# A change to a kernel

A Trainium2 kernel in Tile. Each change is traced through the code before it is run; then its result is given, and at the end why.

## The inputs

From the reference program:

~~~python
D_MODEL = 2048
BATCH = 1
SEQ = 512
DEPTH = 1
DEC_BATCH = 1
DEC_SEQ = 256
PAST_LEN = 128
MIX_WIDTH = D_MODEL
ATTN_HEAD_DIM = 128
ATTN_WIDTH = MIX_WIDTH // 2
ATTN_HEADS = ATTN_WIDTH // ATTN_HEAD_DIM
DILATED_PATTERNS = ((128, 1), (512, 4), (2048, 16))
ATTN_BLOCK = 64
DN_KEY_DIM = 128
DN_VAL_DIM = 128
DN_VAL_WIDTH = MIX_WIDTH - ATTN_WIDTH
DN_HEADS = DN_VAL_WIDTH // DN_VAL_DIM
DN_KEY_WIDTH = DN_HEADS * DN_KEY_DIM
DN_CONV_CH = 2 * DN_KEY_WIDTH + DN_VAL_WIDTH
CONV_WIDTH = 5
CHUNK = 64
N_DIR = 2
PROJ_SIZES = (ATTN_WIDTH, ATTN_WIDTH, ATTN_WIDTH, ATTN_WIDTH,
              DN_KEY_WIDTH, DN_KEY_WIDTH, DN_VAL_WIDTH, DN_VAL_WIDTH,
              N_DIR * DN_HEADS, N_DIR * DN_HEADS)
PROJ_WIDTH = sum(PROJ_SIZES)
NORM_EPS = 1e-6
NEG_BIG = -1e30
kernel_name = 'hybrid_dilated_attn_gated_deltanet_encoder'
_drawn_inputs = setup_inputs
def setup_inputs(seed: int = 0) -> dict:
    key = jax.random.key(seed)
    ks = jax.random.split(key, 11)
    f32 = jnp.float32
    x_prompt = jax.random.normal(ks[0], (BATCH, SEQ, D_MODEL), f32)
    x_sample = jax.random.normal(ks[1], (DEC_BATCH, DEC_SEQ, D_MODEL), f32)
    norm_in_gain = 1.0 + 0.02 * jax.random.normal(ks[2], (DEPTH, D_MODEL), f32)
    w_in = jax.random.normal(ks[3], (DEPTH, D_MODEL, PROJ_WIDTH), f32) * (D_MODEL ** -0.5)
    conv_w = jax.random.normal(ks[4], (DEPTH, CONV_WIDTH, DN_CONV_CH), f32) * (CONV_WIDTH ** -0.5)
    a_log = jnp.log(jax.random.uniform(ks[5], (DEPTH, N_DIR, DN_HEADS), f32, minval=1.0, maxval=16.0))
    dt = jnp.exp(jax.random.uniform(ks[6], (DEPTH, N_DIR, DN_HEADS), f32,
                                    minval=float(np.log(1e-3)), maxval=float(np.log(1e-1))))
    dt_bias = dt + jnp.log(-jnp.expm1(-dt))
    delta_norm_gain = 1.0 + 0.02 * jax.random.normal(ks[7], (DEPTH, DN_VAL_DIM), f32)
    w_out = jax.random.normal(ks[8], (DEPTH, MIX_WIDTH, D_MODEL), f32) * (MIX_WIDTH ** -0.5)
    final_norm_gain = 1.0 + 0.02 * jax.random.normal(ks[9], (D_MODEL,), f32)
    return {'x_prompt': x_prompt, 'x_sample': x_sample, 'norm_in_gain': norm_in_gain, 'w_in': w_in,
            'conv_w': conv_w, 'a_log': a_log, 'dt_bias': dt_bias, 'delta_norm_gain': delta_norm_gain,
            'w_out': w_out, 'final_norm_gain': final_norm_gain}
def setup_inputs(seed=0):
    import zlib
    import numpy as np
    out = dict(_drawn_inputs(seed))
    spreads = {}
    factors = {'norm_in_gain': 4.217, 'delta_norm_gain': 6.963, 'final_norm_gain': 2.786}
    for name, (base, spread) in spreads.items():
        noise = np.random.default_rng([zlib.crc32(name.encode()), seed]).standard_normal(out[name].shape)
        drawn = base * np.exp(spread * noise) if base else spread * noise
        out[name] = jnp.asarray(drawn.astype(out[name].dtype))
    for name, factor in factors.items():
        out[name] = (out[name] * factor).astype(out[name].dtype)
    return out
~~~

## The kernel

This version passes the check below. Parts that the changes do not touch are left out, as marked.

~~~python
import numpy as np
import concourse.bass as bass
import concourse.tile as tile
from concourse import mybir
F32 = mybir.dt.float32
F32R = mybir.dt.float32r
AF = mybir.ActivationFunctionType
ALU = mybir.AluOpType
AX = mybir.AxisListType
PSUM = bass.MemoryType.PSUM
WPRI = 1500
WBUF = (2, 4)
SUB = lambda nc: nc.vector
P = 128
D = 2048
NK = 16
T = 768
TP, TS = 512, 256
NT = T // P
HALF = T // 2
NH = 8
EPS = 1e-6
DK_SCALE = 128.0 ** -0.5
C_ID, C_GT, C_LT, C_LE, C_GE, C_ONE, C_NF, C_NB = [i * P for i in range(8)]
def constants():
    m = np.arange(P)[:, None]
    i = np.arange(P)[None, :]
    f = np.float32
    neg = f(-1e30)
    return np.concatenate([
        (m == i), (m > i), (m < i), (m <= i), (m >= i), np.ones((P, P)),
        np.where(i < m, neg, 0), np.where(i > m, neg, 0),
    ], axis=1).astype(f)
def bias_tables():
    delta = np.arange(896)[None, :] - 384 - np.arange(P)[:, None]
    a = np.abs(delta)
    cnt = sum(((a % d == 0) & (a <= 64 * d)).astype(np.int64) for d in (1, 4, 16))
    lncnt = np.where(cnt > 0, np.log(np.maximum(cnt, 1)), -1e30)
    return np.stack([lncnt - 2.0 ** -(h + 1) * a for h in range(NH)]).astype(np.float32)
MARK=[]
def MK(label,i):
    MARK.append((label,getattr(i,"name",None) or i.ins.name))
    return i
def encoder_kernel(tc, xT, wt, wab, wo, convw, gain, dngain, fgain, alog, dtb, cst, tabs, yT, dbg=None):
    nc = tc.nc
    V, A, G, PE, SY = nc.vector, nc.scalar, nc.gpsimd, nc.tensor, nc.sync
    dbg = dbg or {}
    mixD = tc.dram_tile([NK, P, T], F32, name="mixD")
    with (
        tc.tile_pool(name="cp", bufs=1) as cp,
        tc.tile_pool(name="xp", bufs=1) as xp,
        tc.tile_pool(name="wp", bufs=1) as wp,
        tc.tile_pool(name="pm", bufs=4, space=PSUM) as pm,
        tc.tile_pool(name="pd", bufs=4, space=PSUM) as pd,
    ):
        def side_ps(name):
            return pd.tile([P, 512], F32, tag="sd", name=name)
        def const(c, n, name, dt=F32):
            t = cp.tile([P, n], F32, name=name)
            SY.dma_start(t, cst[:, c:c + n])
            return t
        g_in = cp.tile([P, NK], F32, name="g_in")
        SY.dma_start(g_in, gain)
        def wsplit(src, name):
            with tc.high_priority(offset=WPRI):
                ws = wp.tile([P, 512], F32, tag="wst", name="st" + name, bufs=WBUF[0])
                SY.dma_start(ws, src)
                r = []
                for j in (0, 1):
                    c = slice(256 * j, 256 * j + 256)
                    hi = wp.tile([P, 256], F32R, tag="whi", name=f"hi{name}{j}", bufs=WBUF[1])
                    A.copy(hi, ws[:, c])
                    lo = wp.tile([P, 256], F32R, tag="wlo", name=f"lo{name}{j}", bufs=WBUF[1])
                    V.tensor_tensor(out=lo, in0=ws[:, c], in1=hi.bitcast(F32), op=ALU.subtract)
                    r.append((hi, lo))
            return r
        xh, xl = [None] * NK, [None] * NK
        def xtiles(k, what):
            xh[k] = xp.tile([P, T], F32R, tag=f"xh{k}", name=f"xh_{what}{k}")
            xl[k] = xp.tile([P, T], F32R, tag=f"xl{k}", name=f"xl_{what}{k}")
        def kstep(ps, hi, lo, c0, m, k, first, last):
            for h in (0, 1):
                PE.matmul(ps[h][:m, :HALF], hi[:, c0:c0 + m], xh[k][:, h * HALF:(h + 1) * HALF], start=first, stop=False)
            for h in (0, 1):
                PE.matmul(ps[h][:m, :HALF], hi[:, c0:c0 + m], xl[k][:, h * HALF:(h + 1) * HALF], start=False, stop=False)
            for h in (0, 1):
                PE.matmul(ps[h][:m, :HALF], lo[:, c0:c0 + m], xh[k][:, h * HALF:(h + 1) * HALF], start=False, stop=last)
        def acc_pair(name):
            return [pm.tile([P, 512], F32, tag="mm", name=f"mm{name}_{h}") for h in (0, 1)]
        rB = cp.tile([P, T], F32, name="rB")
        eps_t = cp.tile([P, 1], F32, name="eps_t")
        V.memset(eps_t, EPS)
        def rms_rows(acc, out, ones):
            for h in (0, 1):
                s = slice(h * HALF, (h + 1) * HALF)
                pr = side_ps(f"rms{h}")
                PE.matmul(pr[:, :HALF], ones, acc[:, s], start=True, stop=True)
                A.activation(out[:, s], pr[:, :HALF], AF.Ln, bias=eps_t, scale=1.0 / D)
            A.activation(out, out, AF.Exp, scale=-0.5)
        with tc.tile_pool(name="sp", bufs=1) as sp:
            KB = 256
            TAGS = dict(f768=(3 * KB, 2), kq=(6 * KB, 2), AT=(6 * KB, 1), intra=(6 * KB, 2), XT=(6 * KB, 1), DN=(896, 1),
                        PB=(4 * KB, 1), PBT=(4 * KB, 1), dec=(2 * KB, 1), ktok=(3 * KB, 2), vtok=(3 * KB, 2),
                        oacc=(3 * KB, 1), cacc=(T + 4, 1), tmp=(256, 1), T3=(384, 1))
            def st(tag, shape, name, dt=F32):
                n, bufs = TAGS[tag]
                t = sp.tile([P, n], dt, tag=tag, name=name, bufs=bufs)
                w = int(np.prod(shape))
                v = t[:, :w]
                if len(shape) == 2:
                    v = v.rearrange("p (a b) -> p a b", a=shape[0])
                elif len(shape) == 3:
                    v = v.rearrange("p (a b c) -> p a b c", a=shape[0], b=shape[1])
                return v
            def f768(name):
                return st("f768", (T,), name)
            ps_k0 = acc_pair("k0")
            ps_ab = [side_ps("ab0"), side_ps("ab1")]
            xacc = f768("xacc")
            spots = ("AT", "intra", "XT", "kq", "kq", "oacc", "ktok", "vtok")
            hab = None
            for k in range(NK):
                xst = st(spots[k % 8], (T,), f"xst{k}")
                SY.dma_start(xst, xT[k])
                if k == 0:
                    wst = st("dec", (512,), "wab")
                    SY.dma_start(wst, wab)
                    hab = [st("PB", (512,), "habh", F32R), st("PBT", (512,), "habl", F32R)]
                    A.copy(hab[0], wst)
                    V.tensor_tensor(out=hab[1], in0=wst, in1=hab[0].bitcast(F32), op=ALU.subtract)
                if k % 4 == 0:
                    hk = wsplit(wt[40][:, k * P:(k + 4) * P], f"k0_{k}")
                xtiles(k, "x")
                A.mul(xh[k], xst, g_in[:, k:k + 1])
                V.scalar_tensor_tensor(out=xl[k], in0=xst, scalar=g_in[:, k:k + 1], in1=xh[k].bitcast(F32),
                                       op0=ALU.mult, op1=ALU.subtract)
                if k == 0:
# ... lines 138 to 141 left out
                kstep(ps_k0, *hk[k % 4 // 2], (k % 2) * P, P, k, k == 0, k == NK - 1)
                kstep(ps_ab, *hab, k * 32, 32, k, k == 0, k == NK - 1)
            ident = const(C_ID, P, "ident")
            mgl = st("oacc", (2, P), "mgl")
# ... lines 146 to 150 left out
            cw = cp.tile([P, 24, 5], F32, name="cw")
            SY.dma_start(cw, convw)
            dng = cp.tile([P, 1], F32, name="dng")
            SY.dma_start(dng, dngain)
            L_r, id_r = [], None
            for nm, m in (("gt", m_gt), ("lt", m_lt)):
                t = cp.tile([P, P], F32R, name="r_" + nm)
                A.copy(t, m)
                L_r.append(t)
            id_r = cp.tile([P, P], F32R, name="id_r")
            A.copy(id_r, ident)
            negm = cp.tile([P, 2, P], F32R, name="negm")
# ... lines 163 to 167 left out
            SH = [P, 2, NT, NH]
            def gt(name, dt=F32, shape=SH):
                return cp.tile(shape, dt, name=name)
            scr = st("AT", (6, 2 * NT * NH), "scr")
            def gtmp(j):
                return scr[:, j].rearrange("p (d t h) -> p d t h", d=2, t=NT)
            abs_ = f768("abs_")
            for h in (0, 1):
                s = slice(h * HALF, (h + 1) * HALF)
                V.tensor_tensor(out=abs_[:32, s], in0=ps_ab[h][:32, :HALF], in1=rB[:32, s], op=ALU.mult)
            pg = side_ps("pg")
            for t in range(NT):
                PE.transpose(pg[:, t * 32:(t + 1) * 32], abs_[:32, t * P:(t + 1) * P], ident[:32, :32])
# ... lines 181 to 189 left out
            db16 = cp.tile([P, 2, NH], F32, name="db16")
            SY.dma_start(db16.rearrange("p d h -> p (d h)"), dtb.partition_broadcast(P))
            al16 = cp.tile([P, 2, NH], F32, name="al16")
# ... lines 193 to 214 left out
            V.tensor_tensor(out=glo, in0=gg, in1=ghi.bitcast(F32), op=ALU.subtract)
            pg2 = side_ps("pg2")
            nd = NT * NH
            for d in (0, 1):
# ... lines 219 to 225 left out
            expo = cp.tile([P, 2 * NT], F32, name="expo")
# ... lines 227 to 232 left out
            for i in (0,):
                c = cp.tile([P, T + 8], F32, name=f"cin{i}")
                V.memset(c[:, 0:2], 0.0)
                V.memset(c[:, 514:518], 0.0)
                V.memset(c[:, 774:776], 0.0)
                cins.append(c)
            def project(f, post):
                ps = acc_pair(f"f{f}")
                for q in range(4):
                    hl = wsplit(wt[f][:, q * 512:(q + 1) * 512], f"f{f}_{q}")
                    for kk in range(4):
                        k = q * 4 + kk
                        kstep(ps, *hl[kk // 2], (kk % 2) * P, P, k, k == 0, k == NK - 1)
                    if q == 3:
                        post(ps)
                    yield
            n_cin = [0]
            def conv_silu(ps, ctile, dst_p, dst_s):
# ... lines 251 to 255 left out
                acc = st("cacc", (T + 4,), f"cacc{ctile}")
# ... lines 257 to 263 left out
            def normed(ps, dst, scale=None):
                for h in (0, 1):
                    s = slice(h * HALF, (h + 1) * HALF)
                    if scale is None:
                        V.tensor_tensor(out=dst[:, s], in0=ps[h][:, :HALF], in1=rB[:, s], op=ALU.mult)
                    else:
                        V.scalar_tensor_tensor(out=dst[:, s], in0=ps[h][:, :HALF], scalar=scale, in1=rB[:, s],
                                               op0=ALU.mult, op1=ALU.mult)
            gates = {}
            def gate_post(key):
                def post(ps):
                    g = f768("gate" + key)
                    normed(ps, g)
                    A.activation(g, g, AF.Silu)
                    gates[key] = g
                return post
            tiles6 = ((0, 4), (4, 6))
            def delta_phase():
                dp = sp
                PB = st("PB", (32, 32), "PB")
                PBT = st("PBT", (32, 32), "PBT")
                G.memset(PB, 0.0)
                G.memset(PBT, 0.0)
                XT = st("XT", (2, NT, P), "XT")
                G.memset(XT, 0.0)
                DN = st("DN", (2, NT, 64), "DN")
                G.memset(DN, 0.0)
                DA = [tc.dram_tile([2, 4, NT, 32, 32], F32, name=f"DA{i}") for i in (0, 1)]
                DX = [tc.dram_tile([2, 4, NT, 32, 32], F32, name=f"DX{i}") for i in (0, 1)]
                DD = [tc.dram_tile([2, 4, NT, 32, 32], F32, name=f"DD{i}") for i in (0, 1)]
                kqs, vts = {}, {}
                def q_post(h, slot):
                    def post(ps):
                        if h not in kqs:
                            kqs[h] = st("kq", (NT, 2, P), f"kq{h}")
                        kq = kqs[h]
                        conv_silu(ps, (8 + h) if slot == 0 else h, kq[:, 0:4, slot, :], kq[:, 4:6, slot, :])
                    return post
                def v_post(h):
                    def post(ps):
                        v = f768(f"vT{h}")
                        vts[h] = v
                        v3 = v.rearrange("p (t i) -> p t i", i=P)
                        conv_silu(ps, 16 + h, v3[:, 0:4], v3[:, 4:6])
                    return post
                def side(h):
                    kq, vT = kqs[h], vts[h]
                    ktok = st("ktok", (NT, P), f"ktok{h}")
                    vtok = st("vtok", (NT, P), f"vtok{h}")
                    ss = dp.tile([P, 2 * NT], F32, tag="ss", name=f"ss{h}", bufs=2)
                    for slot in (0, 1):
                        for t0, t1 in tiles6:
                            n = t1 - t0
                            pk = side_ps(f"tr{h}_{slot}{t0}")
                            for t in range(t0, t1):
                                MK(("trk",h),PE.transpose(pk[:, (t - t0) * P:(t - t0 + 1) * P], kq[:, t, slot, :], ident))
                            if slot == 0:
                                A.copy(ktok[:, t0:t1].rearrange("p t i -> p (t i)"), pk[:, :n * P])
                            for t in range(t0, t1):
                                jk = sp.tile([P, P], F32, tag="junk", name=f"jk{h}_{slot}{t}", bufs=1)
                                A.activation(jk, pk[:, (t - t0) * P:(t - t0 + 1) * P], AF.Square,
                                             accum_out=ss[:, slot * NT + t:slot * NT + t + 1])
                            yield
                    V.tensor_scalar(out=ss, in0=ss, scalar1=EPS, scalar2=None, op0=ALU.add)
                    pw = dp.tile([P, 2 * NT], F32, tag="pw", name=f"pw{h}", bufs=2)
                    G.tensor_tensor(out=pw, in0=ss, in1=expo, op=ALU.pow)
                    rk2 = dp.tile([P, NT], F32, tag="rk2", name=f"rk2{h}", bufs=2)
                    V.reciprocal(rk2, ss[:, :NT])
                    rho = dp.tile([P, 2, NT], F32, tag="rho", name=f"rho{h}", bufs=2)
                    nrho = dp.tile([P, 2, NT], F32, tag="nrho", name=f"nrho{h}", bufs=2)
                    rhoe = dp.tile([P, 2, NT], F32, tag="rhoe", name=f"rhoe{h}", bufs=2)
                    V.tensor_tensor(out=rho, in0=beta[:, :, :, h], in1=rk2.unsqueeze(1).to_broadcast([P, 2, NT]), op=ALU.mult)
                    V.tensor_scalar(out=nrho, in0=rho, scalar1=-1.0, scalar2=None, op0=ALU.mult)
                    V.tensor_tensor(out=rhoe, in0=rho, in1=eglm[:, :, :, h], op=ALU.mult)
                    for t0, t1 in tiles6:
                        n = t1 - t0
                        pk = side_ps(f"trv{h}_{t0}")
                        for t in range(t0, t1):
                            PE.transpose(pk[:, (t - t0) * P:(t - t0 + 1) * P], vT[:, t * P:(t + 1) * P], ident)
                        V.tensor_tensor(out=vtok[:, t0:t1], in0=pk[:, :n * P].rearrange("p (t i) -> p t i", i=P),
                                        in1=pw[:, t0:t1].unsqueeze(2).to_broadcast([P, n, P]), op=ALU.mult)
                        yield
                    AT = st("AT", (2, NT, P), f"AT{h}")
                    intra = st("intra", (2, NT, P), f"in{h}")
                    for t0 in range(0, NT, 2):
                        rhl = []
                        for d in (0, 1):
                            rh = dp.tile([P, 2, P], F32R, tag="rh", name=f"rh{h}_{t0}{d}", bufs=1)
                            rl = dp.tile([P, 2, P], F32R, tag="rl", name=f"rl{h}_{t0}{d}", bufs=1)
                            rhl.append((rh, rl))
                            for tt in (0, 1):
                                for dst, gv in ((rh, ghi), (rl, glo)):
                                    G.tensor_scalar(out=dst[:, tt], in0=m_in[d],
                                                    scalar1=gv.bitcast(F32)[:, d, t0 + tt, h:h + 1], scalar2=1.0,
                                                    op0=ALU.mult, op1=ALU.mult)
                        pdc = side_ps(f"dc{h}_{t0}")
                        for d in (0, 1):
                            s = slice(2 * d * P, 2 * (d + 1) * P)
# ... lines 362 to 365 left out
                        A.activation(dec.rearrange("p d t i -> p (d t i)"), pdc, AF.Exp)
                        pq = side_ps(f"kk{h}_{t0}").rearrange("p (t s i) -> p t s i", t=2, s=2)
                        for tt in (0, 1):
                            MK(("kk",h),PE.matmul(pq[:, tt], kq[:, t0 + tt, 0, :], kq[:, t0 + tt], start=True, stop=True))
                        for d in (0, 1):
                            for tt in (0, 1):
# ... lines 372 to 374 left out
                        for d in (0, 1):
                            V.tensor_tensor(out=intra[:, d, t0:t0 + 2], in0=pq[:, :, 1], in1=dec[:, d], op=ALU.mult)
                        yield
                    da, dx, dd = DA[h % 2], DX[h % 2], DD[h % 2]
                    for b in range(4):
# ... lines 380 to 384 left out
                    E = SUB(nc)
# ... lines 386 to 399 left out
                    for d in (0, 1):
                        for b in range(4):
                            r = slice(32 * b, 32 * b + 32)
                            SY.dma_start(XT[r, d, :, r], dx[d, b].rearrange("t j i -> j t i"))
                            if b in ((0, 1, 2), (1, 2, 3))[d]:
                                c = 32 * (b % 2)
                                SY.dma_start(DN[r, d, :, c:c + 32], dd[d, b].rearrange("t j i -> j t i"))
                    yield
                    p1 = side_ps(f"m1_{h}")
                    p1v = p1[:, :NT * 32].rearrange("p (t i) -> p t i", i=32)
                    B = lambda n: slice(32 * n, 32 * n + 32)
# ... lines 411 to 416 left out
                    A.copy(T1, p1v)
                    yield
                    py = side_ps(f"m2_{h}")
                    pyt = py[:, :NT * 32].rearrange("p (t i) -> p t i", i=32)
                    pyn = side_ps(f"m2n_{h}")[:, :NT * 32].rearrange("p (t i) -> p t i", i=32)
                    for t in range(NT):
                        for g in (0, 1):
                            lo_, hi_ = B(2 * g), B(2 * g + 1)
                            PE.matmul(pyt[lo_, t], T1[hi_, t], XT[hi_, 0, t, hi_], start=True, stop=True)
                            PE.matmul(pyt[hi_, t], T1[lo_, t], XT[lo_, 1, t, lo_], start=True, stop=True)
                        PE.matmul(pyn[B(1), t], XT[B(1), 0, t, B(1)], T1[B(1), t], start=True, stop=True)
                        PE.matmul(pyn[B(2), t], XT[B(2), 1, t, B(2)], T1[B(2), t], start=True, stop=True)
                    A.copy(DN[B(1), 0, :, 0:32], pyn[B(1)])
                    A.copy(DN[B(2), 1, :, 32:64], pyn[B(2)])
                    for g in (0, 1):
                        lo_, hi_ = B(2 * g), B(2 * g + 1)
                        V.tensor_copy(XT[lo_, 0, :, hi_], pyt[lo_])
                        V.tensor_copy(XT[hi_, 1, :, lo_], pyt[hi_])
                    yield
                    p3 = side_ps(f"m3_{h}")[:, :NT * 64].rearrange("p (t i) -> p t i", i=64)
                    U, W = slice(0, 64), slice(64, 128)
                    for t in range(NT):
                        PE.matmul(p3[W, t], AT[U, 0, t, W], DN[U, 0, t], start=True, stop=True)
                        PE.matmul(p3[U, t], AT[W, 1, t, U], DN[W, 1, t], start=True, stop=True)
                    T3 = st("T3", (NT, 64), f"T3_{h}")
                    A.copy(T3, p3)
                    yield
                    p4 = side_ps(f"m4_{h}")[:, :NT * 64].rearrange("p (t i) -> p t i", i=64)
                    for t in range(NT):
                        MK(("m4",h),PE.matmul(p4[U, t], T3[W, t], XT[W, 0, t, W], start=True, stop=True))
                        PE.matmul(p4[W, t], T3[U, t], XT[U, 1, t, U], start=True, stop=True)
                    V.tensor_copy(XT[U, 0, :, W], p4[U])
                    V.tensor_copy(XT[W, 1, :, U], p4[W])
                    yield
                    if h == 0 and "XT" in dbg:
                        SY.dma_start(dbg["XT"], XT)
                        SY.dma_start(dbg["AT"], AT)
                        SY.dma_start(dbg["intra"], intra)
                        SY.dma_start(dbg["kq"], kq)
                    oacc = st("oacc", (NT, P), f"oa{h}")
                    seen = set()
                    chains = [dict(d=d, ts=ts if d == 0 else ts[::-1], S=None, c=ci)
                              for ci, (ts, d) in enumerate(((list(range(4)), 0), (list(range(4)), 1), ([4, 5], 0), ([4, 5], 1)))]
                    for s in range(4):
                        live = [c for c in chains if s < len(c["ts"])]
                        for c in live:
                            d, t = c["d"], c["ts"][s]
                            c["nm"] = f"{h}_{d}_{t}"
                            if s == 0:
                                c["R"] = vtok[:, t]
                                continue
                            pk = side_ps("ks" + c["nm"])
                            c["pk"] = pk
                            PE.matmul(pk[:, :P], kq[:, t, 0, :], c["S"], start=True, stop=True)
                            PE.matmul(pk[:, P:2 * P], kq[:, t, 1, :], c["S"], start=True, stop=True)
                            R = dp.tile([P, P], F32, tag="R", name="R" + c["nm"], bufs=2)
                            V.scalar_tensor_tensor(out=R, in0=pk[:, :P], scalar=negegc[:, d, t, h:h + 1], in1=vtok[:, t],
                                                   op0=ALU.mult, op1=ALU.add)
                            c["R"] = R
                            sc = egc[:, d, t, h:h + 1]
                            if t in seen:
                                V.scalar_tensor_tensor(out=oacc[:, t], in0=pk[:, P:2 * P], scalar=sc, in1=oacc[:, t],
                                                       op0=ALU.mult, op1=ALU.add)
                            else:
                                A.mul(oacc[:, t], pk[:, P:2 * P], sc)
                                seen.add(t)
                            yield
                        for c in live:
                            d, t = c["d"], c["ts"][s]
                            pY = side_ps("Y" + c["nm"])
                            MK(("Y",h),PE.matmul(pY[:, :P], XT[:, d, t], c["R"], start=True, stop=True))
                            z = dp.tile([P, P], F32, tag="z", name="z" + c["nm"], bufs=2)
                            A.mul(z, pY[:, :P], rho[:, d, t:t + 1])
                            c["z"] = z
                            if s < len(c["ts"]) - 1:
                                z2 = dp.tile([P, P], F32, tag="z2", name="z2" + c["nm"], bufs=2)
                                V.tensor_scalar(out=z2, in0=pY[:, :P], scalar1=rhoe[:, d, t:t + 1], scalar2=None, op0=ALU.mult)
                                c["z2"] = z2
                            yield
                            pO = side_ps("O" + c["nm"])
                            if s < len(c["ts"]) - 1:
                                PE.matmul(pO[:, P:2 * P], ktok[:, t], c["z2"], start=True, stop=True)
                            PE.matmul(pO[:, :P], intra[:, d, t], z, start=True, stop=True)
                            if s < len(c["ts"]) - 1:
                                if s == 0:
                                    Sn = dp.tile([P, P], F32, tag=f"S{c['c']}", name="S" + c["nm"], bufs=1)
                                    A.copy(Sn, pO[:, P:2 * P])
                                else:
                                    Sn = c["S"]
                                    V.scalar_tensor_tensor(out=Sn, in0=Sn, scalar=egl[:, d, t, h:h + 1],
                                                           in1=pO[:, P:2 * P], op0=ALU.mult, op1=ALU.add)
                                c["S"] = Sn
                            if t in seen:
                                V.tensor_tensor(out=oacc[:, t], in0=oacc[:, t], in1=pO[:, :P], op=ALU.add)
                            else:
                                A.copy(oacc[:, t], pO[:, :P])
                                seen.add(t)
                            yield
                    mo = dp.tile([P, NT], F32, tag="mo", name=f"mo{h}", bufs=2)
                    for t in range(NT):
                        jk = sp.tile([P, P], F32, tag="junk", name=f"jo{h}_{t}", bufs=1)
                        A.activation(jk, oacc[:, t], AF.Square, accum_out=mo[:, t:t + 1])
                    cq = dp.tile([P, NT], F32, tag="cq", name=f"cq{h}", bufs=2)
                    V.tensor_scalar(out=cq, in0=pw[:, NT:], scalar1=DK_SCALE, scalar2=None, op0=ALU.mult)
                    V.tensor_tensor(out=mo, in0=mo, in1=cq, op=ALU.mult)
                    V.tensor_tensor(out=mo, in0=mo, in1=cq, op=ALU.mult)
                    V.tensor_scalar(out=mo, in0=mo, scalar1=1.0 / P, scalar2=EPS, op0=ALU.mult, op1=ALU.add)
                    G.tensor_tensor(out=mo, in0=mo, in1=expo[:, NT:], op=ALU.pow)
                    V.tensor_tensor(out=mo, in0=mo, in1=cq, op=ALU.mult)
                    V.tensor_tensor(out=oacc, in0=oacc, in1=mo.unsqueeze(2).to_broadcast([P, NT, P]), op=ALU.mult)
                    yield
                    while ("d", h) not in gates_ready():
                        yield
                    g = gates.pop(f"d{h}")
                    mx = g
                    for t0, t1 in tiles6:
                        n = t1 - t0
                        po = side_ps(f"tro{h}_{t0}")
                        for t in range(t0, t1):
                            MK(("tro",h),PE.transpose(po[:, (t - t0) * P:(t - t0 + 1) * P], oacc[:, t], ident))
                        V.scalar_tensor_tensor(out=mx[:, t0 * P:t1 * P], in0=po[:, :n * P], scalar=dng[:, 0:1],
                                               in1=g[:, t0 * P:t1 * P], op0=ALU.mult, op1=ALU.mult)
                        yield
                    MK(("mix",h),SY.dma_start(mixD[NH + h], mx))
                return q_post, v_post, side
            def gates_ready():
                return {(k[0], int(k[1:])) for k in gates}
            def attn_phase():
                qkv = {}
                def post_of(h, what):
                    def post(ps):
                        if what == "v":
                            t = f768(f"av{h}")
                        elif what == "q":
                            qkv[h, "qk"] = st("kq", (2, T), f"aqk{h}")
                            t = qkv[h, "qk"][:, 0]
                        else:
                            t = qkv.pop((h, "qk"))[:, 1]
                        normed(ps, t, DK_SCALE if what == "q" else None)
                        qkv[h, what] = t
                    return post
                def side(h):
                    qT, kT, vT = (qkv.pop((h, w)) for w in "qkv")
                    tab = st("DN", (896,), f"tab{h}")
                    SY.dma_start(tab, tabs[h])
                    Vt = st(("ktok", "vtok")[h % 2], (NT, P), f"Vt{h}")
                    ou = st("oacc", (T,), f"ou{h}")
                    for t0, t1 in tiles6:
                        n = t1 - t0
                        pv = side_ps(f"av{h}_{t0}")
                        for t in range(t0, t1):
                            PE.transpose(pv[:, (t - t0) * P:(t - t0 + 1) * P], vT[:, t * P:(t + 1) * P], ident)
                        A.copy(Vt[:, t0:t1].rearrange("p t i -> p (t i)"), pv[:, :n * P])
                        yield
                    for t0, t1 in tiles6:
                        n = t1 - t0
                        w = n * P
                        if n == 4:
                            PTs = [st("AT", (2, w), f"PTa{h}"), st("intra", (2, w), f"PTb{h}")]
                        else:
                            PTs = [st("XT", (2, w), f"PTc{h}")]
                        def scores(qi):
                            t = t0 + qi
                            pS = side_ps(f"S{h}_{t}")
                            PE.matmul(pS[:, :w], qT[:, t * P:(t + 1) * P], kT[:, t0 * P:t1 * P], start=True, stop=True)
                            s = st(("PB", "PBT", "dec")[(h * NT + t) % 3], (512,), f"s{h}_{t}")
                            m = sp.tile([P, 4], F32, tag="m", name=f"m{h}_{t}", bufs=3)
                            o = 384 - P * qi
                            V.tensor_tensor_reduce(out=s[:, :w], in0=pS[:, :w], in1=tab[:, o:o + w], scale=1.0, scalar=-3e38,
                                                   op0=ALU.add, op1=ALU.max, accum_out=m[:, 0:1])
                            V.tensor_scalar(out=m[:, 1:2], in0=m[:, 0:1], scalar1=-1.0, scalar2=None, op0=ALU.mult)
                            A.activation(s[:, :w], s[:, :w], AF.Exp, bias=m[:, 1:2], accum_out=m[:, 2:3])
                            V.reciprocal(m[:, 3:4], m[:, 2:3])
                            V.tensor_scalar(out=s[:, :w], in0=s[:, :w], scalar1=m[:, 3:4], scalar2=None, op0=ALU.mult)
                            return s
                        def flip(qi, s):
                            pT = side_ps(f"T{h}_{t0}_{qi}")
                            for kj in range(n):
                                PE.transpose(pT[:, kj * P:(kj + 1) * P], s[:, kj * P:(kj + 1) * P], ident)
                            for j, PT in enumerate(PTs):
                                A.copy(PT[:, :, qi * P:(qi + 1) * P],
                                       pT[:, 2 * j * P:2 * (j + 1) * P].rearrange("p (k i) -> p k i", i=P))
                        prev = None
                        for qi in range(n):
                            s = scores(qi)
                            yield
                            if prev is not None:
                                flip(*prev)
                                yield
                            prev = (qi, s)
                        flip(*prev)
                        yield
                        pO = side_ps(f"o{h}_{t0}")
                        for kj in range(n):
                            PE.matmul(pO[:, :w], Vt[:, t0 + kj], PTs[kj // 2][:, kj % 2], start=(kj == 0), stop=(kj == n - 1))
                        A.copy(ou[:, t0 * P:t1 * P], pO[:, :w])
                        yield
                    while ("a", h) not in gates_ready():
                        yield
                    g = gates.pop(f"a{h}")
                    mx = g
                    V.tensor_tensor(out=mx, in0=ou, in1=g, op=ALU.mult)
                    SY.dma_start(mixD[h], mx)
                    yield
                return post_of, side
            sides = []
            def advance(n):
                for _ in range(n):
                    if not sides:
                        return
                    if next(sides[0], StopIteration) is StopIteration:
                        sides.pop(0)
            def drain():
                while sides:
                    advance(1)
            def run(f, post, n):
                for _ in project(f, post):
                    advance(n)
            q_post, v_post, dside = delta_phase()
            q_post(0, 0)(ps_k0)
            SD, SA = 6, 4
            post_of, aside = attn_phase()
            late = None
            for h in range(NH):
                if h:
                    run(40 + h, q_post(h, 0), SD)
                run(32 + h, q_post(h, 1), SD)
                run(48 + h, v_post(h), SD)
                sides.append(dside(h))
                if h:
                    run(56 + h - 1, gate_post(f"d{h - 1}"), SD)
            for h in range(NH):
                run(h, post_of(h, "q"), SA)
                run(8 + h, post_of(h, "k"), SA)
                run(16 + h, post_of(h, "v"), SA)
                sides.append(aside(h))
                if h == 0:
                    run(56 + NH - 1, gate_post(f"d{NH - 1}"), SA)
                else:
                    run(24 + h - 1, gate_post(f"a{h - 1}"), SA)
            run(24 + NH - 1, gate_post(f"a{NH - 1}"), SA)
            drain()
            korder = [NH + i for i in range(NH)] + list(range(NH))
            first = [acc_pair("o0"), acc_pair("o1")]
            for i, k in enumerate(korder):
                ms = f768(f"mst{k}")
                SY.dma_start(ms, mixD[k])
                xtiles(k, "m")
                A.copy(xh[k], ms)
                V.tensor_tensor(out=xl[k], in0=ms, in1=xh[k].bitcast(F32), op=ALU.subtract)
                if i % 4 == 0:
                    hl = [wsplit(wo[n][:, i * P:(i + 4) * P], f"o{n}_{i}") for n in (0, 1)]
                for n in (0, 1):
                    kstep(first[n], *hl[n][i % 4 // 2], (i % 2) * P, P, k, i == 0, i == NK - 1)
        if "mix" in dbg:
            SY.dma_start(dbg["mix"], mixD)
        with tc.tile_pool(name="op", bufs=1) as op:
            fg = op.tile([P, NK], F32, name="fg")
            SY.dma_start(fg, fgain)
            yacc = op.tile([P, T], F32, name="yacc")
            ys = []
            for n in range(NK):
                res = op.tile([P, T], F32, tag="res", name=f"res{n}", bufs=2)
# ... lines 680 to 689 left out
                y = op.tile([P, T], F32, tag=f"y{n}", name=f"y{n}")
                ys.append(y)
                for h in (0, 1):
                    s = slice(h * HALF, (h + 1) * HALF)
# ... lines 694 to 699 left out
            rF = op.tile([P, T], F32, name="rF")
# ... lines 701 to 704 left out
def layout(i):
# ... lines 706 to 709 left out
    c = np.ascontiguousarray
    return {
        "xT": c(x.T.reshape(NK, P, T)),
        "wt": c(w[:, :8192].reshape(NK, P, 64, P).transpose(2, 1, 0, 3).reshape(64, P, D)),
# ... lines 714 to 724 left out
def kernel(**inputs):
    import concourse.bacc as bacc
    from concourse.bass_utils import run_bass_kernel_spmd
    arrays = layout(inputs)
    nc = bacc.Bacc("TRN2", target_bir_lowering=False, num_devices=1)
    aps = {n: nc.dram_tensor("in_" + n, a.shape, F32, kind="ExternalInput").ap() for n, a in arrays.items()}
    yT = nc.dram_tensor("out_yT", (NK, P, T), F32, kind="ExternalOutput").ap()
    with tile.TileContext(nc) as tc:
        encoder_kernel(tc, **aps, yT=yT)
    r = run_bass_kernel_spmd(nc, [{"in_" + n: a for n, a in arrays.items()}], core_ids=[0])
    y = r.results[0]["out_yT"].reshape(D, T).T
    return np.ascontiguousarray(y[:TP]).reshape(1, TP, D), np.ascontiguousarray(y[TP:]).reshape(1, TS, D)
~~~

## The check

Each version is built for the chip and then run in the instruction-level simulator with its race detector on. The run must end, and the outputs must be finite and agree with the reference within bounds. A version can fail by a data race, a semaphore race, a deadlock, NaN or inf, wrong values, a read of memory that it has not written, or a refusal by the build. The simulator fills memory that was never written with NaN and refuses most reads of bytes that still belong to an earlier tile. Tile gives a tile its slot at its first write; tiles of one tag take their slots in the order in which the code first writes them, while other ready work may be reordered; a deadlock over slots is found when the kernel is built.

## Change 1, to the kernel above

~~~diff
--- before.py
+++ after.py
@@ -53,8 +53,8 @@
         tc.tile_pool(name="pm", bufs=4, space=PSUM) as pm,
         tc.tile_pool(name="pd", bufs=4, space=PSUM) as pd,
     ):
-        def side_ps(name):
-            return pd.tile([P, 512], F32, tag="sd", name=name)
+        def side_ps(name, tag="sa"):
+            return pd.tile([P, 512], F32, tag=tag, name=name, bufs=2)
         def const(c, n, name, dt=F32):
             t = cp.tile([P, n], F32, name=name)
             SY.dma_start(t, cst[:, c:c + n])
@@ -115,7 +115,7 @@
             def f768(name):
                 return st("f768", (T,), name)
             ps_k0 = acc_pair("k0")
-            ps_ab = [side_ps("ab0"), side_ps("ab1")]
+            ps_ab = [side_ps("ab0", "sb"), side_ps("ab1", "sb")]
             xacc = f768("xacc")
             spots = ("AT", "intra", "XT", "kq", "kq", "oacc", "ktok", "vtok")
             hab = None
@@ -291,7 +291,7 @@
                 DA = [tc.dram_tile([2, 4, NT, 32, 32], F32, name=f"DA{i}") for i in (0, 1)]
                 DX = [tc.dram_tile([2, 4, NT, 32, 32], F32, name=f"DX{i}") for i in (0, 1)]
                 DD = [tc.dram_tile([2, 4, NT, 32, 32], F32, name=f"DD{i}") for i in (0, 1)]
-                kqs, vts = {}, {}
+                kqs, vts, scan_in = {}, {}, {}
                 def q_post(h, slot):
                     def post(ps):
                         if h not in kqs:
@@ -453,6 +453,11 @@
                         SY.dma_start(dbg["AT"], AT)
                         SY.dma_start(dbg["intra"], intra)
                         SY.dma_start(dbg["kq"], kq)
+                    scan_in[h] = (kq, ktok, vtok, XT, intra, rho, rhoe, pw)
+                def scan(h):
+                    while h not in scan_in:
+                        yield
+                    kq, ktok, vtok, XT, intra, rho, rhoe, pw = scan_in.pop(h)
                     oacc = st("oacc", (NT, P), f"oa{h}")
                     seen = set()
                     chains = [dict(d=d, ts=ts if d == 0 else ts[::-1], S=None, c=ci)
@@ -465,7 +470,7 @@
                             if s == 0:
                                 c["R"] = vtok[:, t]
                                 continue
-                            pk = side_ps("ks" + c["nm"])
+                            pk = side_ps("ks" + c["nm"], "sb")
                             c["pk"] = pk
                             PE.matmul(pk[:, :P], kq[:, t, 0, :], c["S"], start=True, stop=True)
                             PE.matmul(pk[:, P:2 * P], kq[:, t, 1, :], c["S"], start=True, stop=True)
@@ -483,7 +488,7 @@
                             yield
                         for c in live:
                             d, t = c["d"], c["ts"][s]
-                            pY = side_ps("Y" + c["nm"])
+                            pY = side_ps("Y" + c["nm"], "sb")
                             MK(("Y",h),PE.matmul(pY[:, :P], XT[:, d, t], c["R"], start=True, stop=True))
                             z = dp.tile([P, P], F32, tag="z", name="z" + c["nm"], bufs=2)
                             A.mul(z, pY[:, :P], rho[:, d, t:t + 1])
@@ -493,7 +498,7 @@
                                 V.tensor_scalar(out=z2, in0=pY[:, :P], scalar1=rhoe[:, d, t:t + 1], scalar2=None, op0=ALU.mult)
                                 c["z2"] = z2
                             yield
-                            pO = side_ps("O" + c["nm"])
+                            pO = side_ps("O" + c["nm"], "sb")
                             if s < len(c["ts"]) - 1:
                                 PE.matmul(pO[:, P:2 * P], ktok[:, t], c["z2"], start=True, stop=True)
                             PE.matmul(pO[:, :P], intra[:, d, t], z, start=True, stop=True)
@@ -531,14 +536,14 @@
                     mx = g
                     for t0, t1 in tiles6:
                         n = t1 - t0
-                        po = side_ps(f"tro{h}_{t0}")
+                        po = side_ps(f"tro{h}_{t0}", "sb")
                         for t in range(t0, t1):
                             MK(("tro",h),PE.transpose(po[:, (t - t0) * P:(t - t0 + 1) * P], oacc[:, t], ident))
                         V.scalar_tensor_tensor(out=mx[:, t0 * P:t1 * P], in0=po[:, :n * P], scalar=dng[:, 0:1],
                                                in1=g[:, t0 * P:t1 * P], op0=ALU.mult, op1=ALU.mult)
                         yield
                     MK(("mix",h),SY.dma_start(mixD[NH + h], mx))
-                return q_post, v_post, side
+                return q_post, v_post, side, scan
             def gates_ready():
                 return {(k[0], int(k[1:])) for k in gates}
             def attn_phase():
@@ -590,7 +595,7 @@
                             V.tensor_scalar(out=s[:, :w], in0=s[:, :w], scalar1=m[:, 3:4], scalar2=None, op0=ALU.mult)
                             return s
                         def flip(qi, s):
-                            pT = side_ps(f"T{h}_{t0}_{qi}")
+                            pT = side_ps(f"T{h}_{t0}_{qi}", "sb")
                             for kj in range(n):
                                 PE.transpose(pT[:, kj * P:(kj + 1) * P], s[:, kj * P:(kj + 1) * P], ident)
                             for j, PT in enumerate(PTs):
@@ -606,7 +611,7 @@
                             prev = (qi, s)
                         flip(*prev)
                         yield
-                        pO = side_ps(f"o{h}_{t0}")
+                        pO = side_ps(f"o{h}_{t0}", "sb")
                         for kj in range(n):
                             PE.matmul(pO[:, :w], Vt[:, t0 + kj], PTs[kj // 2][:, kj % 2], start=(kj == 0), stop=(kj == n - 1))
                         A.copy(ou[:, t0 * P:t1 * P], pO[:, :w])
@@ -619,20 +624,19 @@
                     SY.dma_start(mixD[h], mx)
                     yield
                 return post_of, side
-            sides = []
+            sides = ([], [])
             def advance(n):
                 for _ in range(n):
-                    if not sides:
-                        return
-                    if next(sides[0], StopIteration) is StopIteration:
-                        sides.pop(0)
+                    for q in sides:
+                        if q and next(q[0], StopIteration) is StopIteration:
+                            q.pop(0)
             def drain():
-                while sides:
+                while sides[0] or sides[1]:
                     advance(1)
             def run(f, post, n):
                 for _ in project(f, post):
                     advance(n)
-            q_post, v_post, dside = delta_phase()
+            q_post, v_post, dside, dscan = delta_phase()
             q_post(0, 0)(ps_k0)
             SD, SA = 6, 4
             post_of, aside = attn_phase()
@@ -642,14 +646,15 @@
                     run(40 + h, q_post(h, 0), SD)
                 run(32 + h, q_post(h, 1), SD)
                 run(48 + h, v_post(h), SD)
-                sides.append(dside(h))
+                sides[0].append(dside(h))
+                sides[1].append(dscan(h))
                 if h:
                     run(56 + h - 1, gate_post(f"d{h - 1}"), SD)
             for h in range(NH):
                 run(h, post_of(h, "q"), SA)
                 run(8 + h, post_of(h, "k"), SA)
                 run(16 + h, post_of(h, "v"), SA)
-                sides.append(aside(h))
+                sides[1].append(aside(h))
                 if h == 0:
                     run(56 + NH - 1, gate_post(f"d{NH - 1}"), SA)
                 else:
~~~

### Trace

1. Hunks in order.
- `side_ps`: one PSUM tag "sd" (pool default of 4) becomes "sa" by default or a named tag, with `bufs=2`.
- `ps_ab`: both tiles move to "sb".
- `scan_in`: a new Python dict.
- `side(h)` is cut after the 64-block merge. `scan(h)` takes over kq, ktok, vtok, XT, intra, rho, rhoe, pw.
- In `scan`, `pk`, `pY`, `pO` and `po` go to "sb".
- `delta_phase` returns `scan` as well.
- In attention, `flip`'s `pT` and the output `pO` go to "sb"; `av` and `S` stay in "sa".
- `sides` becomes two queues, and `advance` steps the head of each.
- `dside` goes on queue 0; `dscan` and `aside` go on queue 1.

2. PSUM space. `[P, 512]` F32 is 2 KiB, one bank. "pm" holds 4 banks. "pd" holds sa 2 + sb 2 = 4. That is 8 of 8 banks, the same total as before, so space closes.

3. Startup. `ps_ab` takes both sb slots until `abs_` is formed. Printed calls in that span (`rms`, `pg`, `pg2`) use sa, and `rms` is read by an activation right after its matmul. No printed line asks for sb before `abs_` reads `ps_ab`. Lines 138-141, 146-150 and 219-225 are left out; nothing rests on them.

4. Names. `scan` needs kq, ktok, vtok, XT, intra, rho, rhoe, pw from the tuple: all eight are packed and unpacked in one order. `dp`, `egc`, `negegc`, `egl`, `dng`, `expo`, `ident`, `gates` and `gates_ready` are closures. `gates_ready` is defined after `delta_phase` but before any generator is stepped. No name is missing.

5. Does side(h+1) overwrite XT before scan(h) reads it? XT is one tile for all heads, written by `SY.dma_start(XT[r, d, :, r], ...)` and read by `XT[:, d, t]`. Code order is fixed by the advances. side(0) has 4+2+3+1+1+1+1+1 = 14 printed yields. scan(0) yields, for s=0, 4 chains x 2 = 8; for s=1, 4+8 = 12; for s=2, 2+4 = 6; for s=3, 6: 32, plus one after `mo`. At h=1, `run(41)`, `run(33)` and `run(49)` give 3 x 4 x 6 = 72 advances before side(1) is appended. scan(0)'s XT reads lie near advances 15 to 48, ahead of it. For later heads, scan(h) starts about 3 advances before the end of the gate run and has 72 more before side(h+1) exists. The XT order holds, and Tile orders the accesses as the code issues them.

6. Other shared tiles. kq, intra, ktok, vtok, rho, rhoe and pw have two slots, one per head in flight. oacc has one slot, and scan(h+1) only starts once scan(h) has left the queue. f768 goes vT0, vT1, gate d0, vT2, gate d1 over two slots. vT(h) is read at side advances 5 and 6 in the gate run, and gate d(h-1) is consumed at about advances 19 to 21 of that run, each before its slot's next writer. At the switch to attention, aside(0) sits behind scan(7) in queue 1, so its "XT", "AT" and "DN" tiles come after the delta readers. No ordering fault there.

7. Tag sa in `side`. Most tiles held at once: `pdc` with `pq`, and `py` with `pyn`. Both pairs fit 2. `pdc` is released by the Exp and `pq` by the intra multiply. `py` and `pyn` are both read before `p3`. In attention, sa's `pS` is read by `tensor_tensor_reduce` alone, and sb's `pT` is copied out at once. These close.

8. Tag sb in `scan`, s = 0. Chains 0..3 in turn take `pY` then `pO`, with R being `vtok[:, t]`, so no R tile is used. `pY` is read by z and z2, and `pO` by Sn and oacc; each is released without needing a later sb tile. Two slots suffice.

9. s = 1, first loop. All four chains are live: t = 1, 2, 5, 4. The code issues, for each chain, `pk = side_ps("ks" + c["nm"], "sb")`, two matmuls, then `R = dp.tile([P, P], F32, tag="R", ..., bufs=2)` written from `pk[:, :P]`, then oacc from `pk[:, P:2 * P]`. Only after all four does the second loop issue `PE.matmul(pY[:, :P], XT[:, d, t], c["R"], ...)`. First writes in sb are therefore pk0, pk1, pk2, pk3, pY0, pO0, and so on. First writes in R are R0, R1, R2, R3.

10. Slots by hand.
- pk0 takes sb slot a and pk1 slot b. R0 and R1 take the two R slots. With R0 and the oacc write done, pk0 is released; pk1 likewise.
- pk2 takes slot a and pk3 slot b. Their matmuls need only kq and S, which exist.
- R2 needs the slot of R0, whose last reader is the Y matmul of chain 0.
- That matmul writes pY0, the fifth tile of sb, which needs slot a, so pk2 must be released.
- pk2 is released only after R2 has read `pk[:, :P]`.

The cycle is R2 -> R0 released -> Y of chain 0 -> pY0's slot -> pk2 released -> R2.

11. Can reordering escape it? pY0 cannot take a slot ahead of pk2 and pk3, since tiles of one tag are first written in code order. Slot b is no help: pk3 holds it and waits for R3, which needs R1's slot, freed by the Y of chain 1, later still in sb. The yields between chains only add queue 0 work in sa and change nothing in sb or R.

12. Was it also so before? With four slots in "sd", pk0..pk3 filled them; pk0 and pk1 were released by R0 and R1, pY0 took pk0's slot, Y of chain 0 ran and freed R0, and R2 could be written. Side work of the same head was not interleaved with the scan. The four slots carried the two chains stalled on R plus pY and pO; two slots do not.

13. s = 2 and s = 3 have two live chains, so R0 and R1 fit without a wait; only s = 1 closes the cycle. In attention no sb tile waits on a later one.

14. Weighing. The XT reuse across heads, the riskiest-looking data change, is kept in order by the 72 advances. The cycle at s = 1 of head 0 is reached on every schedule and is met while slots are assigned, before any value is computed. The forecast is a deadlock over slots between tags "sb" and "R", found when the kernel is built.

Verdict before the run: it deadlocks (chance of passing: 4 in 100).

### Result

The version deadlocked.

~~~text
DeadlockException: Deadlock detected!
Tile tab0_9993 (needed by I-9994, InstDMACopy from kernel.py::566) is waiting for a slot of tag 'DN' of pool 'sp' (bufs=1); all of that tag's slots are held by DN_557.
Tile rh1_01_2010 (needed by I-2012, InstTensorScalarPtr from kernel.py::356) is waiting for a slot of tag 'rh' of pool 'sp' (bufs=1); all of that tag's slots are held by rh1_00_2004.
Tile rl1_01_2011 (needed by I-2013, InstTensorScalarPtr from kernel.py::356) is waiting for a slot of tag 'rl' of pool 'sp' (bufs=1); all of that tag's slots are held by rl1_00_2005.
Tile tr1_10_1927 (needed by I-1928, InstMatmult from kernel.py::319) is waiting for a slot of tag 'sa' of pool 'pd' (bufs=2); all of that tag's slots are held by tr1_00_1905, tr1_04_1919.
Tile kq2_2623 (needed by I-2633, InstActivation from kernel.py::262) is waiting for a slot of tag 'kq' of pool 'sp' (bufs=2); all of that tag's slots are held by kq0_565, kq1_1390.
Tile R0_0_5_1477 (needed by I-1478, InstTensorScalarPtr from kernel.py::478) is waiting for a slot of tag 'R' of pool 'sp' (bufs=2); all of that tag's slots are held by R0_0_1_1429, R0_1_2_1435.
Tile Y0_0_1_1486 (needed by I-1487, InstMatmult from kernel.py::492) is waiting for a slot of tag 'sb' of pool 'pd' (bufs=2); all of that tag's slots are held by ks0_0_5_1474, ks0_1_4_1480.
Tile cacc2_2851 (needed by I-2852, InstTensorScalarPtr from kernel.py::258) is waiting for a slot of tag 'cacc' of pool 'sp' (bufs=1); all of that tag's slots are held by cacc10_2627.
Tile mmf43_0_3532 (needed by I-3544, InstMatmult from kernel.py::83) is waiting for a slot of tag 'mm' of pool 'pm' (bufs=4); all of that tag's slots are held by mmf50_0_2859, mmf50_1_2860, mmf57_0_3009, mmf57_1_3010.
Tile hif43_20_3675 (needed by I-3676, InstTensorCopy from kernel.py::72) is waiting for a slot of tag 'whi' of pool 'wp' (bufs=4); all of that tag's slots are held by hif43_00_3536, hif43_01_3540, hif43_10_3606, hif43_11_3610.
[cut]
~~~

## Trying a fix

Steps 9 and 10 found it: R0_0_5 waits behind R0_0_1 and R0_1_2, while Y0_0_1 waits behind ks0_0_5 and ks0_1_4, both tags having bufs=2. Let at most two chains be between pk and Y; pairing them adds no PSUM bank or SBUF byte. The message is cut.

~~~diff
--- before.py
+++ after.py
@@ -463,6 +463,6 @@
                     chains = [dict(d=d, ts=ts if d == 0 else ts[::-1], S=None, c=ci)
                               for ci, (ts, d) in enumerate(((list(range(4)), 0), (list(range(4)), 1), ([4, 5], 0), ([4, 5], 1)))]
-                    for s in range(4):
-                        live = [c for c in chains if s < len(c["ts"])]
+                    for s, first_chain in ((0, 0), (0, 2), (1, 0), (1, 2), (2, 0), (3, 0)):
+                        live = chains[first_chain:first_chain + 2]
                         for c in live:
                             d, t = c["d"], c["ts"][s]
~~~

Two pk tiles fill sb, two R tiles read them, and both banks can be released before Y. The next pair's R tiles then reuse slots freed by earlier Y matmuls. Every chain keeps its state order, and oacc sums only change association. The scan still has 32 yields before mo, so its XT reads precede side(h+1). The risk is a fault beyond head 0 that the deadlock hid, perhaps at the switch to attention; the counts make that unlikely. Chance of passing: 88 in 100.

The patched version passed the check.

The run confirms that pairing the chains removes the deadlock and hides no second fault in the simulator; the patched version was not run on a chip. The patch cures the fault and keeps the tag split and both queues. It gives up issuing all four chains' pk work ahead of the first Y at s = 1. The forecast's "oacc sums only change association" is false: for each t, the additions keep their order and association.

## Why change 1 failed

The rule comes from the text of the check: a tile takes its slot at its first write, in code order within a tag. A tile whose release depends on a later tile of the same tag therefore needs a slot beyond its own. Before the change, "sd" had four slots, so at s = 1 the first pY could take a bank while two pk tiles still waited for R.

On a chip. The build stops while the instructions are being ordered, so no program exists and nothing reaches a chip.

The trace in hindsight. Steps 9 to 11 decided it. Step 12's "Side work of the same head was not interleaved with the scan" is true, but it does not set the versions apart: same-head side work precedes the scan in both. What is new is that the next head's side work is issued while a scan waits for its gate. Step 11's "The yields between chains only add queue 0 work in sa" is false: queue 0 is empty while a scan steps its chains, and the yields let in projection work, which uses neither sb nor R, so the conclusion stands. Step 3 counts `pg` and `pg2` in the span before `abs_` is formed, but both come after it. Step 6 puts the reads of vT(h) in the gate run, but head 0 has none: vT0 is read during `run(41)`, still before its slot's next writer. The recount holds: 14 printed side yields; 8, 12, 6 and 6 scan yields; 72 advances. The pass of the patched version settles the doubts of steps 3, 5, 6 and 7 for the simulator.

To carry over. When a shared PSUM tag is split into smaller ones, take each stretch of code that allocates further tiles before an earlier one is released, and count the tiles of every tag held at once, including the SBUF tag whose release depends on a later tile of the split tag.
